# A change to a kernel

A Trainium2 kernel in Tile. Each change is traced through the code before it is run; then its result is given, and at the end why.

## The inputs

From the reference program:

~~~python
D_MODEL = 1024
BATCH = 1
SEQ = 1024
DEPTH = 1
CHUNK = 64
Q_BLOCK = 128
PLE_DIM = 256
ROPE_THETA = 10000.0
DA_HEADS = 4
DA_QK_DIM = 64
DA_V_DIM = 128
DA_QK_W = DA_HEADS * 2 * DA_QK_DIM
DA_V_W = DA_HEADS * DA_V_DIM
ML_HEADS = 4
ML_DIM = 128
ML_W = ML_HEADS * ML_DIM
ML_CONV = 4
D_FF = 2816
FF_CONV = 3
EPS = 1e-6
IN_SIZES = (DA_QK_W, DA_QK_W, DA_V_W, 2 * ML_W, ML_W, ML_W, 2 * ML_HEADS, D_MODEL, D_MODEL)
N_IN = DA_QK_W * 2 + DA_V_W + 2 * ML_W + ML_W + ML_W + 2 * ML_HEADS + 2 * D_MODEL
kernel_name = "diffattn_mlstm_gated_hybrid_block"
_first_inputs = setup_inputs
_narrow_inputs = setup_inputs
~~~

The reference program's inputs, by name, type and shape:

~~~text
x: float32 [1, 1024, 1024]
p: float32 [1, 1, 1024, 256]
norm1_g: float32 [1, 1024]
w_in: float32 [1, 1024, 5640]
b_if: float32 [1, 8]
conv_m_w: float32 [1, 4, 1024]
lam_q1: float32 [1, 64]
lam_k1: float32 [1, 64]
lam_q2: float32 [1, 64]
lam_k2: float32 [1, 64]
da_norm_g: float32 [1, 128]
ml_norm_g: float32 [1, 128]
w_ya: float32 [1, 512, 1024]
w_yb: float32 [1, 512, 1024]
w_o: float32 [1, 1024, 1024]
norm2_g: float32 [1, 1024]
w_up: float32 [1, 1024, 5632]
conv_f_w: float32 [1, 3, 2816]
conv_f_b: float32 [1, 2816]
w_down: float32 [1, 2816, 1024]
w_ple: float32 [1, 256, 1024]
w_pg: float32 [1, 1024, 1024]
final_g: float32 [1024]
~~~

## The kernel

This version passes the check below. Parts that the changes do not touch are left out, as marked.

~~~python
import itertools
import math
from contextlib import ExitStack
import numpy as np
import concourse.bass as bass
import concourse.tile as tile
from concourse import mybir
from concourse._compat import with_exitstack
F32 = mybir.dt.float32
F32R = mybir.dt.float32r
AF = mybir.ActivationFunctionType
ALU = mybir.AluOpType
AX = mybir.AxisListType
PSUM = bass.MemoryType.PSUM
DRAM = bass.MemoryType.DRAM
P = 128
D = 1024
S = 1024
HALF = 512
KD = D // P
NTB = S // P
H = 4
CHUNK = 64
PLE = 256
D_FF = 2816
NFF = D_FF // P
PLE_TOK = 384
PLE_CHUNKS = ((640, 1024), (256, 640), (0, 256))
FF_GROUPS = (4, 4, 3)
# ... lines 30 to 36 stand in the diff
LATE_O = True
LATE_D = True
WARM = 12
HI_ACT = (1, 3, 5)
SS_CUT = 6
LO_M = "DDDDDDD"
LO_O = "DDDDDDD"
LO_UP = "DDDDDDD"
LO_DOWN = "DDDDDDD"
EPS = 1e-6
LAM_INIT = 0.8 - 0.6 * math.exp(-0.3 * 0)
NEG = -3.0e38
MASKED = -1.0e30
T_Q, T_K, T_VA, T_QM, T_KM, T_VM, T_OM, T_GA, T_GB = 0, 4, 8, 12, 16, 20, 24, 28, 36
_VEC_COLS = {}
_vec_n = 0
for _name, _w in (
    ("g1", KD), ("g2", KD), ("gf", KD),
# ... lines 55 to 61 left out
def block_kernel(ctx: ExitStack, tc: tile.TileContext, a: dict, out: bass.AP):
    nc = tc.nc
    PE, ACT, DVE, POOL, SP = nc.tensor, nc.scalar, nc.vector, nc.gpsimd, nc.sync
    cst = ctx.enter_context(tc.tile_pool(name="cst", bufs=1))
    wp = ctx.enter_context(tc.tile_pool(name="wp", bufs=3))
    xp = ctx.enter_context(tc.tile_pool(name="xp", bufs=16))
    ps_ctx = ExitStack()
    pools = {}
    def psum_phase(tag, **bufs):
        ps_ctx.close()
        pools.clear()
        for kind, n in bufs.items():
            pools[kind] = ps_ctx.enter_context(tc.tile_pool(name=f"ps_{kind}_{tag}", bufs=n, space=PSUM))
    psum_phase("a", big=2, acc=2, mid=2)
    drp = ctx.enter_context(tc.tile_pool(name="drp", bufs=1, space=DRAM))
    vec = cst.tile([P, N_VEC], F32, tag="vec", name="vec")
    SP.dma_start(out=vec, in_=a["vecs"])
    ident = cst.tile([P, P], F32, tag="ident", name="ident")
    ones = cst.tile([P, P], F32, tag="ones", name="ones")
    DVE.memset(ones, 1.0)
    mhalf = cst.tile([P, NTB], F32, tag="mhalf", name="mhalf")
    DVE.memset(mhalf, -0.5)
    def v(name, i=0, n=1):
        lo = _VEC_COLS[name][0] + i
        return vec[:, lo:lo + n]
    def acc(name):
        return pools["acc"].tile([P, HALF], F32, tag="acc", name=name)
    def mid(name):
        if "mid" not in pools:
            return acc(name)
        return pools["mid"].tile([P, HALF], F32, tag="mid", name=name)
    def big(name):
        return pools["big"].tile([P, S], F32, tag="big", name=name)
# ... lines 95 to 97 left out
    def split(hi, lo, src, scale=None, lo_eng=None):
        if scale is None:
            ACT.activation(out=hi, in_=src, func=AF.Copy)
            (lo_eng or DVE).tensor_tensor(out=lo, in0=src, in1=hi.bitcast(F32), op=ALU.subtract)
        else:
            ACT.activation(out=hi, in_=src, func=AF.Copy, scale=scale)
            DVE.scalar_tensor_tensor(
                out=lo, in0=src, scalar=scale, in1=hi.bitcast(F32), op0=ALU.mult, op1=ALU.subtract)
    def load_w(dram, k0, k1, lo_eng=None):
        pieces = []
        for k in range(k0, k1, 4):
            n = min(4, k1 - k)
            wf = wp.tile([P, 4, P], F32, tag="wf", name="wf")[:, :n]
            wh = wp.tile([P, 4, P], F32R, tag="wh", name="wh")[:, :n]
            wl = wp.tile([P, 4, P], F32R, tag="wl", name="wl")[:, :n]
            SP.dma_start(out=wf, in_=dram[:, k:k + n, :])
            split(wh, wl, wf, lo_eng=lo_eng)
            pieces += [(wh[:, i], wl[:, i]) for i in range(n)]
        return pieces
    def cut(rhs, c):
        return [(xh[:, c], xl[:, c]) for xh, xl in rhs]
    def gemm_part(w, rhs, ps, first=True, last=True):
        n = len(w)
        for k in range(n):
            wh, wl = w[k]
            xh, xl = rhs[k]
            PE.matmul(ps, wh, xh, start=(first and k == 0), stop=False)
            PE.matmul(ps, wh, xl, start=False, stop=False)
            PE.matmul(ps, wl, xh, start=False, stop=(last and k == n - 1))
        return ps
    def gemm(w, rhs, name, evict, wide=False):
        pw = big(name) if wide else None
        for half in range(2):
            c = half_slice(half)
            evict(half, c, gemm_part(w, cut(rhs, c), pw[:, c] if wide else acc(name)))
    def rms_cols(ss, dst, tbs, name):
        pcol = mid(f"pcol_{name}")
        n = len(tbs)
        for i, tb in enumerate(tbs):
            for q, part in enumerate(ss):
                PE.matmul(pcol[:, i:i + 1], part[:, i * P:(i + 1) * P], ones[:, 0:1], start=(q == 0), stop=(q == len(ss) - 1))
        ms = cst.tile([P, NTB], F32, tag="rms_ms", name="ms")
        DVE.tensor_scalar(out=ms[:, :n], in0=pcol[:, :n], scalar1=1.0 / D, scalar2=EPS, op0=ALU.mult, op1=ALU.add)
        POOL.tensor_tensor(out=dst[:, tbs[0]:tbs[0] + n], in0=ms[:, :n], in1=mhalf[:, :n], op=ALU.pow)
    def rms_diag(cols, tbs, pbc):
        for i, tb in enumerate(tbs):
            dg = cst.tile([P, P], F32, tag="rms_dg", name="dg", bufs=2)
            DVE.tensor_scalar(out=dg, in0=ident, scalar1=cols[:, tb:tb + 1], scalar2=None, op0=ALU.mult)
            PE.matmul(pbc[:, i * P:(i + 1) * P], ones, dg, start=True, stop=True)
    def rms_bcast(cols, tbs, dst, name):
        for q in range(0, len(tbs), 4):
            pbc = mid(f"pbc_{name}")
            rms_diag(cols, tbs[q:q + 4], pbc)
            n = len(tbs[q:q + 4])
            ACT.activation(out=dst[:, q * P:(q + n) * P], in_=pbc[:, :n * P], func=AF.Copy)
# ... lines 153 to 158 stand in the diff
    first = {T_Q: [], T_K: []}
    xg = []
    with tc.tile_pool(name="ld", bufs=3) as ld:
        ss = [ld.tile([P, S], F32, tag=f"ss{q}", name="ss1", bufs=1) for q in range(2)]
        for k in range(KD):
            xt = ld.tile([P, S], F32, tag="xt", name="xt", bufs=6)
            SP.dma_start(out=xt, in_=a["xT"][k * P:(k + 1) * P, :])
            for t, k0 in {0: ((T_Q, 0), (T_K, 0)), 1: ((T_Q, 4),), 2: ((T_K, 4),)}.get(k, ()):
# ... lines 167 to 172 stand in the diff
                ACT.activation(out=hi, in_=xt, func=AF.Copy, scale=v("g1", k))
            else:
                DVE.tensor_scalar(out=hi, in0=xt, scalar1=v("g1", k), scalar2=None, op0=ALU.mult)
            DVE.scalar_tensor_tensor(out=lo, in0=xt, scalar=v("g1", k), in1=hi.bitcast(F32),
                                     op0=ALU.mult, op1=ALU.subtract)
            if k in (0, SS_CUT):
                ACT.activation(out=ss[k > 0], in_=xt, func=AF.Square)
            else:
                sq = ld.tile([P, S], F32, tag="sq", name="sq")
                ACT.activation(out=sq, in_=xt, func=AF.Square)
                part = ss[k > SS_CUT]
                DVE.tensor_tensor(out=part, in0=part, in1=sq, op=ALU.add)
            xg.append((hi, lo))
        ahead = {}
        for t in (T_Q, T_K):
            pw = big("ps_k") if t == T_K else None
            ahead[t] = [gemm_part(first[t], cut(xg, half_slice(half)),
                                  pw[:, half_slice(half)] if pw is not None else acc("ps_q"))
# ... lines 191 to 197 stand in the diff
            z_w[t] = load_w(a["w_in"][t], 0, KD)
    def z_tile(t, name, evict):
        if t in ahead:
            for half, ps in enumerate(ahead.pop(t)):
                evict(half, half_slice(half), ps)
            return
# ... lines 204 to 237 stand in the diff
    HS, XS, ES = "h", "X", "e"
    slot_pools = {XS: xp}
    def tt(eng, out, in0, in1, op):
        eng.tensor_tensor(out=out, in0=in0, in1=in1, op=op)
    def copy(out, ps):
        ACT.activation(out=out, in_=ps, func=AF.Copy)
    def slot_tile(tag, shape, name):
        return slot_pools[tag].tile(shape, F32R, tag=tag, name=name)
    def combo(tag, name):
        t = slot_tile(tag, [P, S], name)
        return t[:, H0], t[:, H1]
    def new_blocks(n=KD // 2):
        return {m: [None] * n for m in BLOCKS}
    def put(blocks, name, i, src, tag, lo_eng):
        blocks[name][i] = combo(tag, name)
        split(*blocks[name][i], src, lo_eng=lo_eng)
    def w_split(src, lo_eng):
        n = src.shape[1]
        wh = wp.tile([P, 4, P], F32R, tag="wh", name="wh")[:, :n]
        wl = wp.tile([P, 4, P], F32R, tag="wl", name="wl")[:, :n]
        split(wh, wl, src, lo_eng=lo_eng)
        return [(wh[:, k], wl[:, k]) for k in range(n)]
    def ws(n, name):
        return wp.tile([P, 4, P], F32, tag="wf", name=name)[:, :n]
    def left_operands(jobs):
        for src1, src2, n, engs, order in jobs:
            if src2 is None:
                for blk in order:
                    yield load_pre((src1, blk), n)
                continue
            def load(src):
                t = wr.tile([P, 4, P], F32, tag="wr", name="wr")[:, :n]
                SP.dma_start(out=t, in_=src)
# ... lines 271 to 276 left out
            for blk in order:
# ... lines 278 to 286 left out
                yield w_split(src, POOL if engs[BLOCKS_BY_USE.index(blk)] == "P" else DVE)
    left, w_queue = [], []
    def next_w():
        while len(w_queue) < 3:
            w_queue.append(next(left[0], None))
        return w_queue.pop(0)
    def start_products(jobs):
        left[:] = [left_operands(jobs)]
        w_queue[:] = [next(left[0]) for _ in range(2)]
    def products(blocks, order=BLOCKS_BY_USE):
        bank = {b: acc(b) for b in ("b2", "b3", "b4")}
        for blk in order:
# ... lines 299 to 302 left out
            for k in range(n):
                (wh, wl), (xh, xl) = w[k], rhs[k]
                PE.matmul(bank[b], wh, xh, start=(k == 0 and not more), stop=False, **kw)
                PE.matmul(bank[b], wh, xl, start=False, stop=False, **kw)
                PE.matmul(bank[b], wl, xh, start=False, stop=(k == n - 1), **kw)
            yield blk, bank[b]
    def normed_blocks(blocks, src, gain, norm=True):
        hs = []
        for i in range(KD):
            hs.append(xp.tile([P, S], F32, tag=XS, name="hs"))
            if src is None:
                SP.dma_start(out=hs[i], in_=a["xT"][i * P:(i + 1) * P, :])
        def normed(i, c):
            if not norm:
                if c == H0:
                    ACT.activation(out=hs[i][:, c], in_=src[i][:, c], func=AF.Copy, scale=v(gain, i))
# ... lines 319 to 321 left out
            DVE.scalar_tensor_tensor(out=hs[i][:, c], in0=(src or hs)[i][:, c], scalar=v(gain, i), in1=rstd[:, c],
# ... lines 323 to 343 left out
        def step_5():
            t4 = []
            for i in range(4):
                t4.append(wp.tile([P, HALF], F32, tag="wf", name="t4"))
# ... lines 348 to 357 left out
    def mlstm_gates(at):
        small = at.tile([P, HALF], F32, tag="sw", name="gsmall", bufs=1)
        wgf = small[:, 0:64].rearrange("p (k g) -> p k g", k=KD)
        SP.dma_start(out=wgf, in_=a["w_g"])
        wg = at.tile([P, S], F32R, tag="e", name="wg", bufs=4)
        POOL.memset(wg.bitcast(F32), 0.0)
        wg = wg.rearrange("p (k c) -> p k c", k=KD)
        split(wg[:, :, 0:8], wg[:, :, 8:16], wgf)
        g16 = at.tile([16, S], F32, tag="raw", name="g16", bufs=2)
        for half in range(2):
            c = half_slice(half)
            pgt = acc("pg")
            for k in range(KD):
                PE.matmul(pgt, wg[:, k, :], xg[k][0][:, c], start=(k == 0), stop=False)
                PE.matmul(pgt, wg[:, k, :], xg[k][1][:, c], start=False, stop=(k == KD - 1))
            ACT.activation(out=g16[:, c], in_=pgt[0:16, :], func=AF.Copy)
        pg = mid("pgT")
        for tb in range(NTB):
            PE.transpose(pg[:, tb * 16:(tb + 1) * 16], g16[:, tb * P:(tb + 1) * P], ident[0:16, 0:16])
        gl = small[:, 64:128].rearrange("p (t g) -> p t g", t=NTB)
        gc = small[:, 128:192].rearrange("p (g t) -> p g t", g=8)
        pgv = pg[:, :NTB * 16].rearrange("p (t g) -> p t g", t=NTB)
        ACT.activation(out=gl, in_=pgv[:, :, 8:16], func=AF.Copy)
        DVE.tensor_tensor(out=gl, in0=pgv[:, :, 0:8], in1=gl, op=ALU.add)
        DVE.tensor_tensor(
            out=gc, in0=gl.rearrange("p t g -> p g t"),
            in1=rcol.unsqueeze(1).to_broadcast([P, 8, NTB]), op=ALU.mult)
        rows_t = at.tile([32, S], F32, tag="raw", name="rows", bufs=2)
        rows = [rows_t[:, i * P:(i + 1) * P] for i in range(6)]
        gcf = small[:, 128:192]
        pr = mid("pr")
        PE.transpose(pr[0:32, 0:P], gcf[:, 0:32], ident)
        PE.transpose(pr[0:32, P:2 * P], gcf[:, 32:64], ident)
        ig, fx = rows[0], rows[1]
        DVE.tensor_scalar(out=ig, in0=pr[0:32, 0:P], scalar1=v("bi")[0:32], scalar2=None, op0=ALU.add)
        DVE.tensor_scalar(out=fx, in0=pr[0:32, P:2 * P], scalar1=v("bf")[0:32], scalar2=None, op0=ALU.add)
        y, z, z2, pz = rows[2:6]
        DVE.scalar_tensor_tensor(out=y, in0=fx, scalar=-1.0, in1=fx, op0=ALU.mult, op1=ALU.max)
        ACT.activation(out=y, in_=y, func=AF.Exp, scale=-1.0)
        DVE.tensor_scalar(out=z, in0=y, scalar1=2.0, scalar2=None, op0=ALU.add)
        DVE.reciprocal(out=z, in_=z)
        DVE.tensor_tensor(out=z, in0=z, in1=y, op=ALU.mult)
        DVE.tensor_tensor(out=z2, in0=z, in1=z, op=ALU.mult)
        DVE.tensor_scalar(out=pz, in0=z2, scalar1=1.0 / 15.0, scalar2=None, op0=ALU.mult)
        for d in (13, 11, 9, 7, 5, 3):
            DVE.scalar_tensor_tensor(out=pz, in0=pz, scalar=1.0 / d, in1=z2, op0=ALU.add, op1=ALU.mult)
        DVE.scalar_tensor_tensor(out=pz, in0=pz, scalar=1.0, in1=z, op0=ALU.add, op1=ALU.mult)
        DVE.tensor_scalar(out=fx, in0=fx, scalar1=0.0, scalar2=None, op0=ALU.min)
        DVE.scalar_tensor_tensor(out=fx, in0=pz, scalar=-2.0, in1=fx, op0=ALU.mult, op1=ALU.add)
        b, u, ml = rows[2], rows[0], rows[3]
        DVE.tensor_tensor_scan(out=b, data0=ones[0:32, :], data1=fx, initial=0.0, op0=ALU.mult, op1=ALU.add)
        DVE.tensor_tensor(out=u, in0=ig, in1=b, op=ALU.subtract)
        DVE.tensor_tensor_scan(out=ml, data0=u, data1=u, initial=NEG, op0=ALU.max, op1=ALU.max)
        pl = mid("pl")
        PE.transpose(pl[0:1, 0:32], ml[:, P - 1:P], ident[0:32, 0:32])
        PE.transpose(pl[0:1, 32:64], b[:, P - 1:P], ident[0:32, 0:32])
        el = small[0:1, 192:256]
        DVE.tensor_copy(out=el, in_=pl[0:1, 0:64])
        mp = rows_t[0:1, 6 * P:6 * P + 32]
        DVE.memset(mp, 0.0)
        for h in range(H):
            DVE.tensor_tensor_scan(
                out=mp[:, h * 8 + 1:h * 8 + 8], data0=el[:, h * 8:h * 8 + 7],
                data1=el[:, 32 + h * 8:32 + h * 8 + 7], initial=0.0, op0=ALU.max, op1=ALU.add)
        pc = mid("pc")
        PE.matmul(pc[0:32, 0:1], mp, ones[0:1, 0:1], start=True, stop=True)
        mpc = at.tile([32, 1], F32, tag="cc", name="mpc", bufs=3)
        DVE.tensor_copy(out=mpc, in_=pc[0:32, 0:1])
        nm_, bm, wi, em, wk = rows[4], rows[5], rows[1], rows[5], rows[2]
        DVE.tensor_scalar(out=nm_, in0=ml, scalar1=mpc, scalar2=-1.0, op0=ALU.max, op1=ALU.mult)
        DVE.tensor_tensor(out=bm, in0=b, in1=nm_, op=ALU.subtract)
        ACT.activation(out=wi, in_=nm_, func=AF.Exp, bias=mpc)
        ACT.activation(out=em, in_=bm, func=AF.Exp, scale=-1.0)
        ACT.activation(out=wk, in_=u, func=AF.Exp, bias=nm_[:, P - 1:P])
        SP.dma_start(out=bc_d[0], in_=nm_)
        SP.dma_start(out=bc_d[1], in_=wi)
        pt = mid("pt")
# ... lines 435 to 449 stand in the diff
        dram_tiles(*d) for d in (("ao", H), ("hm", H - 1), ("ya", KD), ("ga", KD), ("gb", KD)))
    def load_split_to(hi, lo, src, lo_eng):
        for c in (H0, H1):
            raw = lo[:, c].bitcast(F32)
            SP.dma_start(out=raw, in_=src[:, c])
            split(hi[:, c], lo[:, c], raw, lo_eng=lo_eng)
        return hi, lo
    ao_hl = []
    def ao_load(h, halves=(0, 1)):
        ao_hl.append([qk_tile(n) for n in ("hi", "lo")])
        for half in halves:
            c = half_slice(half)
            SP.dma_start(out=ao_hl[h][1][:, c].bitcast(F32), in_=ao_d[h][:, c])
    def ao_split(h, half):
        hi, lo = (t[:, half_slice(half)] for t in ao_hl[h])
        split(hi, lo, lo.bitcast(F32))
    pre_d = {}
    def load_pre(key, n):
        wh, wl = (wp.tile([P, 4, P], F32R, tag=t, name=t)[:, :n] for t in ("wh", "wl"))
        for q, t in enumerate((wh, wl)):
            SP.dma_start(out=t.bitcast(F32), in_=pre_d[key][:, q, :n])
        return [(wh[:, k], wl[:, k]) for k in range(n)]
    with tc.tile_pool(name="att", bufs=1) as at:
        sc_ = at.tile([P, 256], F32, tag="raw", name="lamv", bufs=2)
        SP.dma_start(out=sc_, in_=a["lam"].partition_broadcast(P))
        tab_c = at.tile([P, S], F32, tag="tabc", name="tab_c")
        tab_s = at.tile([P, S], F32, tag="tabs", name="tab_s")
        SP.dma_start(out=tab_c, in_=a["rope_c"])
        SP.dma_start(out=tab_s, in_=a["rope_s"])
        lp = at.tile([P, 2, 64], F32, tag="oh", name="lp", bufs=2)
        lr = at.tile([P, 2], F32, tag="lr", name="lr")
        lv = sc_.rearrange("p (m two d) -> p m two d", m=2, two=2)
        DVE.tensor_tensor(out=lp, in0=lv[:, :, 0, :], in1=lv[:, :, 1, :], op=ALU.mult)
        DVE.tensor_reduce(out=lr, in_=lp, axis=AX.X, op=ALU.add)
        ACT.activation(out=lr, in_=lr, func=AF.Exp)
        neglam = at.tile([P, 1], F32, tag="neglam", name="neglam")
        DVE.tensor_tensor(out=neglam, in0=lr[:, 1:2], in1=lr[:, 0:1], op=ALU.subtract)
        DVE.tensor_scalar(out=neglam, in0=neglam, scalar1=-LAM_INIT, scalar2=None, op0=ALU.add)
        def raw_tile(name="raw"):
            return at.tile([P, S], F32, tag="raw", name=name, bufs=2)
        UP, DN = slice(0, 64), slice(64, 128)
        def rope_evict(scale, split_parts):
            raw = raw_tile()
            def evict(half, c, ps):
                sw = at.tile([P, HALF], F32, tag="sw", name="sw", bufs=1)
                r = raw[:, c]
                DVE.scalar_tensor_tensor(out=r, in0=ps, scalar=scale, in1=rstd[:, c], op0=ALU.mult, op1=ALU.mult)
                for g in range(4):
                    o = g ^ 1
                    SP.dma_start(out=sw[g * 32:(g + 1) * 32, :], in_=raw[o * 32:(o + 1) * 32, c])
                DVE.tensor_tensor(out=r, in0=r, in1=tab_c[:, c], op=ALU.mult)
                DVE.tensor_tensor(out=sw, in0=sw, in1=tab_s[:, c], op=ALU.mult)
                DVE.tensor_tensor(out=r, in0=r, in1=sw, op=ALU.add)
                split_parts(raw, c)
            return evict
        qs, ks, vas = {}, {}, {}
        def make_q(h):
            qh, ql = qs[h] = qk_tile("qh"), qk_tile("ql")
            def parts(rt, c):
                split(qh[:, c], ql[:, c], rt[:, c])
            yield from z_tile(T_Q + h, "ps_q", rope_evict(0.125, parts))
        def make_k(h):
            kh, kl = ks[h] = qk_tile("kh"), qk_tile("kl")
# ... lines 513 to 526 stand in the diff
            def raw_of(src):
                t = tile_of()[:, :src.shape[1]]
                SP.dma_start(out=t, in_=src)
                return t
            def put_ahead(key, t):
                n = t.shape[1]
                hi = tile_of(F32R)[:, :n]
                split(hi, t.bitcast(F32R), t)
                pre_d[key] = drp.tile([P, 2, n, P], F32, tag="pre" + "_".join(map(str, key)), name="pre")
                for q, part in enumerate((hi.bitcast(F32), t)):
                    SP.dma_start(out=pre_d[key][:, q], in_=part)
            for name, n in (("w_ya", 4), ("w_yb", 4), ("w_ple", 2)):
                for j in range(KD):
                    put_ahead((name, j), raw_of(a[name][j][:, :n]))
                    yield
            for name, u1, u2 in (("w_up", a["w_up"][0], a["w_up"][NFF]),
                                 ("w_down", a["w_down"][0], a["w_down"][KD // 2])):
                A11, A12, A21, A22 = u1[:, :4], u1[:, 4:8], u2[:, :4], u2[:, 4:8]
                for blk, srcs in (("B11", (A11,)), ("T1", (A21, A22)), ("T2", (A21, A22, A11)), ("B21", (A12,)),
                                  ("T3", (A21, A11)), ("B22", (A21, A22, A11, A12)), ("T4", (A22,))):
                    t = raw_of(srcs[0])
                    for i, src in enumerate(srcs[1:]):
# ... lines 549 to 557 left out
                    yield
        def norm_tail(h, oh, s2, half):
# ... lines 560 to 563 left out
            po = mid("po")
            for i in range(4):
                PE.transpose(po[:, i * P:(i + 1) * P], oh[:, i, :], ident)
            if (h, half) == (H - 1, 1):
                hi, lo = (t[:, H1] for t in ao_hl[h])
                split(hi, lo, po, scale=v("gda"))
                return
            o = oh.rearrange("p a b -> p (a b)")
            ACT.activation(out=o, in_=po, func=AF.Copy, scale=v("gda"))
            SP.dma_start(out=ao_d[h][:, half_slice(half)], in_=o)
        tails = []
        acc4 = []
        if True:
            def weights(h, qb):
# ... lines 578 to 580 left out
                rs = at.tile([P, 2], F32, tag="rsum", name="rsum", bufs=3)
                nm = at.tile([P, 2], F32, tag="nmax", name="nmax", bufs=3)
                def scores(o, n0, n1):
                    terms = (qh, kh), (qh, kl), (ql, kh)
                    for i, (q_, k_) in enumerate(terms):
                        for m, r in enumerate((UP, DN)):
                            PE.matmul(o[m], q_[r, qc], k_[r, n0:n1], start=(i == 0), stop=(i == len(terms) - 1))
                def expo(m, e, s_):
                    ACT.activation(out=e, in_=s_, func=AF.Exp, bias=nm[:, m:m + 1], scale=1.0,
                                   accum_out=rs[:, m:m + 1])
                if nk <= HALF:
                    ps = big("ps_s").rearrange("p (m k) -> p m k", m=2)
# ... lines 593 to 595 left out
                    et = at.tile([P, S], F32, tag="e", name="e", bufs=4)
# ... lines 597 to 599 left out
                else:
                    pss, es = [big("ps_s") for _ in range(2)], []
# ... lines 602 to 604 left out
                    for m, ps in enumerate(pss):
                        DVE.memset(ps[0:CHUNK, nk - CHUNK:nk], NEG)
                        DVE.tensor_reduce(out=nm[:, m:m + 1], in_=ps[:, :nk], axis=AX.X, op=ALU.max, negate=True)
                        et = at.tile([P, S], F32, tag="e", name="e", bufs=4)
                        expo(m, et[:, :nk], ps[:, :nk])
                        es.append(et[:, :nk])
                return es, rs
            def transposed(es, rs, qb):
                rr = at.tile([P, 2], F32, tag="rr", name="rr", bufs=3)
                DVE.reciprocal(out=rr, in_=rs)
                cc = at.tile([P, 1], F32, tag="cc", name="cc", bufs=3)
# ... lines 616 to 618 left out
                wT = at.tile([P, S], F32, tag="wT", name="wT", bufs=2)
                for j0 in range(0, qb + 1, 4):
                    j1 = min(qb + 1, j0 + 4)
                    pt = mid("pt")
                    for j in range(j0, j1):
                        PE.transpose(pt[:, (j - j0) * P:(j - j0 + 1) * P], es[0][:, j * P:(j + 1) * P], ident)
                    ACT.activation(out=wT[:, j0 * P:j1 * P], in_=pt[:, :(j1 - j0) * P], func=AF.Copy)
                return es, rr, wT
            def values(h, qb, es, rr, wT):
                va = vas[h]
                pav = mid("pav")
                for j in range(qb + 1):
                    PE.matmul(pav[:, :P], wT[:, j * P:(j + 1) * P], va[:, j, :], start=(j == 0), stop=(j == qb))
                i = qb % 4
                if i == 0:
                    acc4[:] = [at.tile([P, 4, P], F32, tag="oh", name="oh", bufs=2),
                               at.tile([P, 4], F32, tag="s2", name="s2", bufs=2)]
                oh, s2 = acc4
                DVE.tensor_scalar(out=oh[:, i, :], in0=pav[:, :P], scalar1=rr[:, 0:1], scalar2=None, op0=ALU.mult)
                ACT.activation(out=es[0][:, 0:P], in_=oh[:, i, :], func=AF.Square, accum_out=s2[:, i:i + 1])
                if i == 3:
                    tails.append((h, oh, s2, qb // 4))
                if tails and i == 1:
                    norm_tail(*tails.pop())
# ... lines 643 to 653 stand in the diff
        for (h, qb), nxt in zip(blocks, blocks[1:] + [None]):
# ... lines 655 to 669 stand in the diff
                    ao_load(qb)
                elif qb < 6:
                    ao_split(qb // 2 - 1, qb % 2)
            w = w_next
        ao_load(H - 2)
        ao_load(H - 1, (0,))
        for _ in ahead_steps:
            pass
        pull(steps, 4)
        norm_tail(*tails.pop())
        for _ in steps:
            pass
        for h, half in ((H - 2, 0), (H - 2, 1), (H - 1, 0)):
            ao_split(h, half)
    psum_phase("m", acc=4, mid=4)
    hp = slot_pools[HS] = ctx.enter_context(tc.tile_pool(name="hp", bufs=12))
    wr = ctx.enter_context(tc.tile_pool(name="wr", bufs=5))
    zb = new_blocks()
    with tc.tile_pool(name="yp", bufs=4) as yp:
        def y_a(js, bank):
            ws = [load_pre(("w_ya", j), 4) for j in js]
            ps = [[bank("ps_ya") for _ in range(2)] for _ in js]
            for h in range(H):
                for w, banks in zip(ws, ps):
                    for half, ps_ in enumerate(banks):
                        gemm_part(w[h:h + 1], cut(ao_hl[h:h + 1], half_slice(half)), ps_, first=h == 0, last=h == H - 1)
            for j, banks in zip(js, ps):
                for half, ps_ in enumerate(banks):
                    t = yp.tile([P, HALF], F32, tag="yo", name="ya")
                    copy(t, ps_)
                    SP.dma_start(out=ya_d[j][:, half_slice(half)], in_=t)
        steps = normed_blocks(zb, None, "g1")
        y_a((0, 1), acc)
        steps[0]()
        steps[1]()
        for j in range(2, KD):
            y_a((j,), mid if j % 4 > 1 else acc)
            if j in (2, 3):
                steps[j]()
        steps[4]()
    aop_ctx.close()
    GATE_PAIRS = [(T_GA + 4, T_GA + 5), (T_GA + 6, T_GA + 7)] + [(T_GB + j, T_GB + j + 1) for j in range(0, KD, 2)]
    pair_jobs = [(T_QM, T_KM), GATE_PAIRS[0]]
    for h in range(H):
        pair_jobs.append((T_OM + h, T_GA + h))
        if h + 1 < H:
            pair_jobs.append((T_QM + h + 1, T_KM + h + 1))
        pair_jobs += GATE_PAIRS[h + 1:h + 2] if h + 1 < H else GATE_PAIRS[h + 1:]
    start_products([(a["w_in"][t1], a["w_in"][t2], 4, LO_M, BLOCKS_BY_USE) for t1, t2 in pair_jobs])
    hm_hl = [], []
    merged = new_blocks()
    mw_ctx = ExitStack()
    mw = mw_ctx.enter_context(tc.tile_pool(name="mw", bufs=4))
    mask = mw.tile([P, P], F32, tag="mask", name="mask", bufs=1)
    SP.dma_start(out=mask, in_=a["mask"])
    def work(name, w=S, dtype=F32):
        return mw.tile([P, w], dtype, tag="m", name=name)
    def s_tile(tag, bufs=1):
# ... lines 728 to 730 left out
        for blk, ps in products(blocks):
# ... lines 732 to 739 left out
    def make_qk(h):
        cvs = [mw.tile([P, S], F32, tag="cv", name="cv", bufs=3) for _ in range(2)]
# ... lines 742 to 770 left out
    def gate_out(t, half, val):
        c = half_slice(half)
        if t < T_GB:
            y = s_tile("sg", 2)
            SP.dma_start(out=y, in_=ya_d[t - T_GA][:, c])
            tt(DVE, val, val, y, ALU.mult)
        SP.dma_start(out=(ga_d[t - T_GA] if t < T_GB else gb_d[t - T_GB])[:, c], in_=val)
    def gate_pair(t1, t2, om=None):
        def ready(row, half, t):
            if row == 0 and om is not None:
# ... lines 781 to 786 left out
    def mlstm_head(h):
        v1 = v1s[h]
# ... lines 789 to 791 left out
        SP.dma_start(out=wb, in_=bc_d[1, g, :].rearrange("c t -> (c t)").partition_broadcast(P))
        dec = mw.tile([P, NTB], F32, tag="dec", name="dec", bufs=2)
        DVE.tensor_copy(out=dec, in_=wb.rearrange("p (c t) -> p c t", c=NTB)[:, :, P - 1])
        DVE.tensor_tensor(out=wb, in0=wb, in1=qT, op=ALU.mult)
        xb = work("xb")
        SP.dma_start(out=xb, in_=bc_d[0, g, :].rearrange("c t -> (c t)").partition_broadcast(P))
        xv = xb.rearrange("p (c t) -> p c t", c=NTB)
        DVE.tensor_tensor(out=xv, in0=xv, in1=mask.unsqueeze(1).to_broadcast([P, NTB, P]), op=ALU.add)
        for c in range(NTB):
            ACT.activation(out=xv[:, c, :], in_=xv[:, c, :], func=AF.Exp, bias=mg[:, 0, h * 8 + c:h * 8 + c + 1])
        kw = work("kw")
        for half in range(2):
            hs = half_slice(half)
            pS, pk = acc("pS"), acc("pk")
            for c in range(4):
                cs, cg = slice(c * P, (c + 1) * P), slice((4 * half + c) * P, (4 * half + c + 1) * P)
                PE.matmul(pS[:, cs], kT[:, cg], qT[:, cg], start=True, stop=True)
                PE.transpose(pk[:, cs], kT[:, cg], ident)
# ... lines 810 to 813 left out
        num = work("num", NTB * (P + 1)).rearrange("p (c e) -> p c e", c=NTB)
        C = None
        for c in range(NTB):
            cs = slice(c * P, (c + 1) * P)
            pn = mid("pn")
            PE.matmul(pn[:, :P + 1], xb[:, cs], v1[:, c, :], start=True, stop=(c == 0))
            if c:
                PE.matmul(pn[:, :P + 1], wb[:, cs], C, start=False, stop=True)
            ACT.activation(out=num[:, c, :], in_=pn[:, :P + 1], func=AF.Copy)
            if c < NTB - 1:
                pc = mid("pc")
                PE.matmul(pc[:, :P + 1], kw[:, cs], v1[:, c, :], start=True, stop=True)
# ... lines 826 to 832 left out
        def col(name):
            return mw.tile([P, NTB], F32, tag=name, name=name, bufs=2)
        rd, mu, var = col("rd"), col("mu"), col("var")
        DVE.scalar_tensor_tensor(out=rd, in0=num[:, :, P], scalar=-1.0, in1=num[:, :, P], op0=ALU.mult, op1=ALU.max)
        DVE.tensor_tensor(out=rd, in0=rd, in1=mg[:, 2, g], op=ALU.max)
        DVE.reciprocal(out=rd, in_=rd)
        DVE.tensor_reduce(out=mu, in_=num[:, :, 0:P], axis=AX.X, op=ALU.add)
        DVE.tensor_scalar(out=mu, in0=mu, scalar1=-1.0 / P, scalar2=None, op0=ALU.mult)
        DVE.tensor_tensor(out=num[:, :, 0:P], in0=num[:, :, 0:P],
                          in1=mu.unsqueeze(2).to_broadcast([P, NTB, P]), op=ALU.add)
        DVE.tensor_tensor(out=num[:, :, 0:P], in0=num[:, :, 0:P],
                           in1=rd.unsqueeze(2).to_broadcast([P, NTB, P]), op=ALU.mult)
        for c in range(NTB):
            ACT.activation(out=xb[:, c * P:(c + 1) * P], in_=num[:, c, 0:P], func=AF.Square, accum_out=var[:, c:c + 1])
        DVE.tensor_scalar(out=var, in0=var, scalar1=1.0 / P, scalar2=EPS, op0=ALU.mult, op1=ALU.add)
        POOL.tensor_tensor(out=var, in0=var, in1=mhalf, op=ALU.pow)
        DVE.tensor_tensor(out=num[:, :, 0:P], in0=num[:, :, 0:P],
                           in1=var.unsqueeze(2).to_broadcast([P, NTB, P]), op=ALU.mult)
        return num
    def mlstm_out(h, num):
        om = vmp.tile([P, NTB, P + 1], F32, tag="vm", name="om").rearrange("p a b -> p (a b)")[:, 0:S]
        gate_pair(T_OM + h, T_GA + h, om)
        for half in range(2):
            pt = mid("pt")
            for i in range(4):
                PE.transpose(pt[:, i * P:(i + 1) * P], num[:, half * 4 + i, 0:P], ident)
            c = half_slice(half)
            DVE.scalar_tensor_tensor(out=om[:, c], in0=pt, scalar=v("gml"), in1=om[:, c], op0=ALU.mult, op1=ALU.mult)
            if h < H - 1:
                SP.dma_start(out=hm_d[h][:, c], in_=om[:, c])
# ... lines 863 to 865 left out
    for h in range(H):
        num = mlstm_head(h)
        om = mlstm_out(h, num)
        if h + 1 < H:
            qks.append(make_qk(h + 1))
            gate_pair(*GATE_PAIRS[h + 1])
    for h in range(H - 1):
        hi = mw.tile([P, S], F32R, tag="cv", name="hmh", bufs=3)
        lo = vmp.tile([P, NTB, P + 1], F32R, tag="vm", name="hml").rearrange("p a b -> p (a b)")[:, 0:S]
        load_split_to(hi, lo, hm_d[h], DVE)
        for c, parts in zip((H0, H1), hm_hl):
            parts.append((hi[:, c], lo[:, c]))
    lo = work("hml", dtype=F32R)
    for c, parts in zip((H0, H1), hm_hl):
        hi = mw.tile([P, HALF], F32R, tag="sg", name="hmh", bufs=2)
        split(hi, lo[:, c], om[:, c], lo_eng=DVE)
        parts.append((hi, lo[:, c]))
    for pair in GATE_PAIRS[H:]:
        gate_pair(*pair)
# ... lines 885 to 887 left out
    def lo_eng(k):
        return POOL if (LO_YB, LO_YB_LAST)[n >= KD - 2][k] == "P" else DVE
    for n, j in enumerate(OUT_ORDER):
        i = j % 4
        m = work("mg")
        SP.dma_start(out=m, in_=gb_d[j])
        gs = [s_tile(t) for t in (("s1", "u2") if n % 2 == 0 else ("s5", "c"))]
        for half in range(2):
            SP.dma_start(out=gs[half], in_=ga_d[j][:, half_slice(half)])
# ... lines 897 to 899 left out
        def evict(half, c, ps):
            tt(DVE, m[:, c], ps, m[:, c], ALU.mult)
            tt(DVE, m[:, c], gs[half], m[:, c], ALU.add)
            if n % 2 == 0 and half == 0:
                put(merged, "B11", i, k1[:, H0], next(slots), lo_eng(0))
            elif n % 2 == 0:
                tt(DVE, k1[:, H0], k1[:, H1], k1[:, H0], ALU.subtract)
                put(merged, "T1", i, k1[:, H0], next(slots), lo_eng(1))
            elif half == 1:
                tt(DVE, k1[:, H0], k2[:, H1], k1[:, H0], ALU.subtract)
                put(merged, "T2", i, k1[:, H0], next(slots), lo_eng(2))
                tt(DVE, k1[:, H1], k2[:, H1], k1[:, H1], ALU.subtract)
                put(merged, "T3", i, k1[:, H1], next(slots), lo_eng(3))
                put(merged, "B22", i, k2[:, H1], next(slots), lo_eng(4))
                if last:
                    tt(DVE, k1[:, H0], k2[:, H0], k1[:, H0], ALU.subtract)
                    put(merged, "T4", i, k1[:, H0], next(slots), lo_eng(6))
            else:
                put(merged, "B21", i, k2[:, H0], next(slots), lo_eng(5))
                if not last:
                    tt(DVE, k1[:, H0], k2[:, H0], k1[:, H0], ALU.subtract)
                    put(merged, "T4", i, k1[:, H0], next(slots), lo_eng(6))
        last = LATE_O and n == KD - 1
        w = load_pre(("w_yb", j), 4)
        if n == KD - 1:
            start_products([(a["w_o"][j], a["w_o"][j + 4], 4, LO_O, o_order(j)) for j in range(KD // 2)])
        for half in (1, 0) if n % 2 and not last else (0, 1):
            evict(half, half_slice(half), gemm_part(w, hm_hl[half], acc("ps_yb")))
    mw_ctx.close()
    vmp_ctx.close()
    xr = ctx.enter_context(tc.tile_pool(name="xr", bufs=6))
    xr0 = ctx.enter_context(tc.tile_pool(name="xr0", bufs=2, side="right"))
    x1 = [None] * KD
    ff_ctx = ExitStack()
    ff = ff_ctx.enter_context(tc.tile_pool(name="ff", bufs=2, side="right"))
    ss2 = ff.tile([P, S], F32, tag="ac", name="ss2", bufs=3)
    def half_of(tag, bufs=2, dtype=F32):
# ... lines 937 to 943 left out
    for j in range(KD // 2):
        for q in (j, j + 4):
            x1[q] = (xr if j else xr0).tile([P, S], F32, tag="x1", name="x1")
            SP.dma_start(out=x1[q], in_=a["xT"][q * P:(q + 1) * P, :])
        for blk, ps in products(merged, o_order(j)):
# ... lines 949 to 959 left out
        if j == 1:
            tags = (("s1", 1), ("u2", 1)), (("s5", 2), ("s5", 2))
            for k in range(PLE // P):
                ph.append([])
                for half in range(2):
                    if k == 0:
                        hi, lo = (half_of(*t, dtype=F32R) for t in tags[half])
                    else:
                        t = ff.tile([P, S], F32R, tag="ac", name="ph", bufs=3)
                        hi, lo = t[:, H0], t[:, H1]
                    t = wp.tile([P, HALF], F32, tag="wf", name="pf")
                    SP.dma_start(out=t, in_=a["pT"][k * P:(k + 1) * P, half_slice(half)])
                    split(hi, lo, t)
                    ph[k].append((hi, lo))
    pd = [drp.tile([P, S], F32, tag=f"pd{j}", name=f"pd{j}") for j in range(PLE_EARLY)]
# ... lines 975 to 979 left out
    for n, f0 in zip(FF_GROUPS, f0s):
        jobs += [(a["w_down"][j][:, f0:f0 + 2 * n, :], a["w_down"][j + KD // 2][:, f0:f0 + 2 * n, :], n, LO_DOWN, down_order(j, f0))
                 if j or f0 else ("w_down", None, n, LO_DOWN, down_order(j, f0)) for j in range(KD // 2)]
    def ple_early(j):
# ... lines 984 to 986 left out
        for half in range(2):
            ps = gemm_part(w, [p[half] for p in ph], acc("ps_p"))
            t = wr.tile([P, HALF], F32, tag="wr", name="pp")
            copy(t, ps)
            SP.dma_start(out=pd[j][:, half_slice(half)], in_=t)
            yield
    gd = [{m: drp.tile([P, HALF], F32, tag=f"gd{i}{m}", name=f"gd{i}{m}") for m in BLOCKS} for i in range(NFF // 2)]
    def up_pair(t, ff, rest, after):
        ac = ff.tile([P, S], F32, tag="ac", name="ac", bufs=3)
        ar0 = ff.tile([P, 2 + HALF], F32, tag="ar", name="ar0")
        ar1 = ff.tile([P, 2 + HALF], F32, tag="ar", name="ar1")
        def conv(half, ar):
            o = ac[:, half_slice(half)]
            ACT.activation(out=o, in_=ar[:, 2:], func=AF.Identity, scale=v("cf", t * 3 + 2), bias=v("cb", t))
# ... lines 1001 to 1006 left out
        for blk, ps in products(hb):
# ... lines 1008 to 1011 left out
            elif blk == "T2":
                copy(u2, ps)
                while rest:
                    rest.pop()()
            elif blk == "B21":
                tt(DVE, ar0[:, 2:], ps, s1, ALU.add)
                tt(DVE, ar0[:, 2:], ar0[:, 2:], rstd[:, H0], ALU.mult)
            elif blk == "T3":
                tt(DVE, s5, ps, s5, ALU.add)
            elif blk == "B22":
                tt(DVE, ar1[:, 2:], ps, u2, ALU.add)
                tt(DVE, ar1[:, 2:], ar1[:, 2:], rstd[:, H1], ALU.mult)
# ... lines 1024 to 1026 left out
        def finish(part=None):
# ... lines 1028 to 1034 left out
            tt(DVE, ac, ac, rstd, ALU.mult)
            g = gd[t // 2]
            def store(m, src):
                SP.dma_start(out=g[m], in_=src)
            if t % 2 == 0:
# ... lines 1040 to 1042 left out
                even.append(ac)
            else:
                p = even.pop()
# ... lines 1046 to 1053 left out
        rest.append(finish)
# ... lines 1055 to 1058 left out
    def build(gi, m):
        for k in range(FF_GROUPS[gi]):
            hi, lo = gblocks[gi][m][k] = combo(group_slots[gi].pop(0), m)
            raw = lo.bitcast(F32)
            SP.dma_start(out=raw, in_=gd[f0s[gi] // 2 + k][m])
            split(hi, lo, raw, lo_eng=DVE)
    even, rest = [], []
    early = itertools.chain(*(ple_early(j) for j in range(PLE_EARLY)))
    hb = new_blocks()
    steps = normed_blocks(hb, x1, "g2", norm=False)
    next(early)
    steps[0]()
    rms_cols([ss2], rcol, ALL_TB, "n2")
    steps[1]()
    for _ in range(2):
        next(early)
    rms_bcast(rcol, ALL_TB, rstd, "n2")
    steps[2]()
    for _ in early:
        pass
    for t in range(NFF):
        if t == 0:
            up_pair(t, ff, rest, lambda m: dict(zip(("B11", "T1"), steps[3:])).get(m, lambda: None)())
# ... lines 1082 to 1086 left out
    x2 = [None] * KD
    def split_x2(j, half):
        c = half_slice(half)
        if x2[j] is None:
            x2[j] = [slot_tile(x2_slots.pop(0), [P, S], "x2") for _ in range(2)]
# ... lines 1092 to 1095 left out
        for blk, ps in products(gblocks[gi], down_order(j, f0s[gi])):
# ... lines 1097 to 1111 left out
    with tc.tile_pool(name="fin", bufs=2) as fp:
        def load_wpg(j):
            hi, lo = (slot_tile(wpg_slots.pop(0), [P, KD, P], "wpg") for _ in range(2))
            for k in range(0, KD, 4):
                wf = wp.tile([P, 4, P], F32, tag="wf", name="wf")
# ... lines 1117 to 1161 left out
        for _ in pending:
# ... lines 1163 to 1175 left out
def _layout(inp):
    f = {k: np.asarray(x) for k, x in inp.items()}
    w_in = f["w_in"][0]
# ... lines 1179 to 1184 left out
    def put(name, arr):
        lo, hi = _VEC_COLS[name]
# ... lines 1187 to 1207 left out
        "w_in": _tiles(w_main),
# ... lines 1209 to 1231 left out
~~~

## The check

Each version is built for the chip and then run in the instruction-level simulator with its race detector on. The run must end, and the outputs must be finite and agree with the reference within bounds. A version can fail by a data race, a semaphore race, a deadlock, NaN or inf, wrong values, a read of memory that it has not written, or a refusal by the build. The simulator fills memory that was never written with NaN and refuses most reads of bytes that still belong to an earlier tile. Tile gives a tile its slot at its first write; tiles of one tag take their slots in the order in which the code first writes them, while other ready work may be reordered; a deadlock over slots is found when the kernel is built.

## Change 1, to the kernel above

~~~diff
--- before.py
+++ after.py
@@ -30,7 +30,7 @@
 PLE_EARLY = 8
 OUT_ORDER = (0, 4, 1, 5, 2, 6, 3, 7)
 Z_STEP = 2
-PULLS = (1, 2, 0)
+PULLS = ((2, 2, 0), (1, 2, 0), (1, 2, 0), (1, 1, 0))
 PULL_START = 2
 LO_YB = "DDDDDDD"
 LO_YB_LAST = "DDDDDDD"
@@ -153,6 +153,47 @@
     ALL_TB = list(range(NTB))
     rstd = cst.tile([P, S], F32, tag="rstd", name="rstd1")
     rcol = cst.tile([P, NTB], F32, tag="rcol", name="rcol")
+    vmp_ctx = ExitStack()
+    vmp = vmp_ctx.enter_context(tc.tile_pool(name="vmp", bufs=4, side="right"))
+    v1s = []
+    aop_ctx = ExitStack()
+    NQK = 8
+    qkp = aop_ctx.enter_context(tc.tile_pool(name="qkp", bufs=NQK, side="right"))
+    def qk_tile(name):
+        return qkp.tile([P, S], F32R, tag="qk", name=name)
+    v_w = {}
+    def vm_tile():
+        return vmp.tile([P, 2, 4, P], F32R, tag="vm", name="vw")
+    def v_load(t, place1=vm_tile, place2=vm_tile):
+        v_w[t] = []
+        for k, place in ((0, place1), (4, place2)):
+            hi, lo = place(), place()
+            for i in range(2):
+                wf = wp.tile([P, 4, P], F32, tag="wf", name="wf")
+                SP.dma_start(out=wf, in_=a["w_in"][t + i][:, k:k + 4, :])
+                split(hi[:, i], lo[:, i], wf)
+            v_w[t].append((hi, lo))
+    def v_pair(t, name, outs, wide=False):
+        w = v_w.pop(t)
+        for tb in range(NTB):
+            if not wide:
+                ps = acc(name)[:, 0:2 * P]
+            else:
+                if tb % 4 == 0:
+                    pw = big(name)
+                ps = pw[:, tb % 4 * 2 * P:(tb % 4 + 1) * 2 * P]
+            ps3 = ps.rearrange("p (a b) -> p a b", a=2)
+            for k in range(KD):
+                hi, lo = (q[:, :, k % 4] for q in w[k // 4])
+                xh, xl = (q[:, tb * P:(tb + 1) * P] for q in xg[k])
+                PE.matmul(ps3, xh, hi, start=(k == 0), stop=False)
+                PE.matmul(ps3, xh, lo, start=False, stop=False)
+                PE.matmul(ps3, xl, hi, start=False, stop=(k == KD - 1))
+                if k == 3:
+                    yield
+            for i, out_ in enumerate(outs(tb)):
+                ACT.activation(out=out_, in_=ps[:, i * P:(i + 1) * P], func=AF.Copy, scale=rcol[:, tb:tb + 1])
+            yield
     warm = mid("warm")
     for _ in range(WARM):
         PE.matmul(warm[:, :P], ones, ones, start=True, stop=True)
@@ -167,6 +208,8 @@
                 first[t] += load_w(a["w_in"][t], k0, k0 + 4, lo_eng=DVE)
             if k == 3:
                 SP.dma_start(out=ident, in_=a["ident"])
+            if k == 7:
+                v_load(T_VA)
             hi = xp.tile([P, S], F32R, tag="X", name="xh")
             lo = xp.tile([P, S], F32R, tag="X", name="xl")
             if k in HI_ACT:
@@ -191,7 +234,7 @@
                         for half in range(2)]
         rms_cols(ss, rcol, ALL_TB, "n1")
         rms_bcast(rcol, ALL_TB, rstd, "n1")
-    z_order = [T_VA] + [t + h for h in range(1, H) for t in (T_Q, T_K, T_VA)] + [T_VM + h for h in range(H)]
+    z_order = [t + h for h in range(1, H) for t in (T_Q, T_K)]
     z_w = {}
     def load_z(t):
         if t in z_order and t not in z_w:
@@ -204,34 +247,17 @@
         load_z(t)
         w = z_w.pop(t)
         z_order.remove(t)
-        wide = big(name) if t == T_VA else None
         for half in range(2):
             if half and z_order:
                 load_z(z_order[0])
             c = half_slice(half)
-            ps = acc(name) if wide is None else wide[:, c]
+            ps = acc(name)
             for k in range(0, KD, Z_STEP):
                 last = k + Z_STEP == KD
                 gemm_part(w[k:k + Z_STEP], cut(xg[k:k + Z_STEP], c), ps, first=k == 0, last=last)
                 if last:
                     evict(half, c, ps)
                 yield
-    def tok_tile(t, tmp, tk, name):
-        later = []
-        def evict(half, c, ps):
-            fm = tmp()
-            DVE.tensor_tensor(out=fm[:, c], in0=ps, in1=rstd[:, c], op=ALU.mult)
-            later.append((half, fm))
-        for _ in z_tile(t, f"ps_{name}", evict):
-            yield
-            while later:
-                half, fm = later.pop()
-                pt = mid("pt")
-                for i in range(4):
-                    PE.transpose(pt[:, i * P:(i + 1) * P], fm[:, (half * 4 + i) * P:(half * 4 + i + 1) * P], ident)
-                ACT.activation(
-                    out=tk[:, half * 4:half * 4 + 4, 0:P],
-                    in_=pt.rearrange("p (a b) -> p a b", a=4), func=AF.Copy)
     BLOCKS_BY_USE = ("B11", "T1", "T2", "B21", "T3", "B22", "T4")
     BLOCKS_BY_BUILD = ("B11", "T1", "B21", "T2", "B22", "T3", "T4")
     BLOCKS = ("B11", "T1", "T2", "B21", "T3", "B22", "T4")
@@ -435,15 +461,7 @@
         for i, r in enumerate((u, wk, em)):
             PE.transpose(pt[:, i * 32:(i + 1) * 32], r, ident[0:32, 0:32])
         ACT.activation(out=mg.rearrange("p a b -> p (a b)"), in_=pt[:, 0:96], func=AF.Copy)
-    vmp_ctx = ExitStack()
-    vmp = vmp_ctx.enter_context(tc.tile_pool(name="vmp", bufs=4, side="right"))
-    v1s = []
-    aop_ctx = ExitStack()
-    NQK = 8
-    qkp = aop_ctx.enter_context(tc.tile_pool(name="qkp", bufs=NQK, side="right"))
-    def qk_tile(name):
-        return qkp.tile([P, S], F32R, tag="qk", name=name)
-    PRE = 4
+    PRE = 2
     def dram_tiles(name, n):
         return [drp.tile([P, S], F32, tag=f"{name}{j}", name=f"{name}{j}") for j in range(n)]
     ao_d, hm_d, ya_d, ga_d, gb_d = (
@@ -513,14 +531,26 @@
             def parts(rt, c):
                 split(kh[:, c], kl[:, c], rt[:, c])
             yield from z_tile(T_K + h, "ps_k", rope_evict(1.0, parts))
-        def make_va(h):
-            vas[h] = at.tile([P, NTB, P], F32, tag="va", name="va", bufs=4)
-            yield from tok_tile(T_VA + h, raw_tile, vas[h], "va")
+        def make_va(h, wide=False):
+            for i in range(2):
+                vas[h + i] = at.tile([P, NTB, P], F32, tag="va", name="va", bufs=5)
+            yield from v_pair(T_VA + h, "ps_va", lambda tb: [vas[h + i][:, tb, :] for i in range(2)], wide)
+        def va_place():
+            return at.tile([P, 2, 4, P], F32R, tag="va", name="vw", bufs=5)
+        def raw_place():
+            return at.tile([P, 2, 4, P], F32R, tag="raw", name="vw", bufs=2)
         def make_v1(h):
-            v1 = vmp.tile([P, NTB, P + 1], F32, tag="vm", name="v1")
-            v1s.append(v1)
-            yield from tok_tile(T_VM + h, raw_tile, v1, "v1")
-            DVE.memset(v1[:, :, P:P + 1], 1.0)
+            for _ in range(2):
+                v1s.append(vmp.tile([P, NTB, P + 1], F32, tag="vm", name="v1"))
+            pair = v1s[h:h + 2]
+            yield from v_pair(T_VM + h, "ps_v1", lambda tb: [v1[:, tb, 0:P] for v1 in pair])
+            for v1 in pair:
+                DVE.memset(v1[:, :, P:P + 1], 1.0)
+        def with_v(steps, at_, t, *places):
+            for i, _ in enumerate(steps):
+                if i == at_:
+                    v_load(t, *places)
+                yield
         def split_ahead():
             def tile_of(dt=F32):
                 return at.tile([P, 4, P], dt, tag="pr", name="pr", bufs=PRE)
@@ -643,11 +673,15 @@
         def pull(steps, n=1):
             for _ in range(n):
                 next(steps, None)
-        for steps in (make_q(0), make_k(0), make_va(0)):
+        load_z(z_order[0])
+        for steps in (make_q(0), make_k(0), make_va(0, True)):
             for _ in steps:
                 pass
+        v1_first = make_v1(0)
         steps = itertools.chain(
-            *(make(h) for h in range(1, H) for make in (make_q, make_k, make_va)), *(make_v1(h) for h in range(H)))
+            make_q(1), with_v(make_k(1), 0, T_VA + 2), make_va(2),
+            make_q(2), with_v(make_k(2), 4, T_VM, vm_tile, va_place), itertools.islice(v1_first, 8),
+            make_q(3), make_k(3), v1_first, itertools.repeat(None, 4), make_v1(2))
         blocks = [(h, qb) for h in range(H) for qb in range(NTB)]
         w = None
         ahead_steps = split_ahead()
@@ -655,15 +689,16 @@
             if qb == 0:
                 if h == H - 1:
                     mlstm_gates(at)
+                    v_load(T_VM + 2, va_place, raw_place)
             if w is None:
                 pull(steps, PULL_START)
                 w = weights(h, qb)
             w_next = weights(*nxt) if nxt else None
-            pull(steps, PULLS[0])
+            pull(steps, PULLS[h][0])
             t = transposed(*w, qb)
-            pull(steps, PULLS[1])
+            pull(steps, PULLS[h][1])
             values(h, qb, *t)
-            pull(steps, PULLS[2])
+            pull(steps, PULLS[h][2])
             pull(ahead_steps, 1 + (qb % 4 == 3))
             if h == H - 1:
                 if qb < 2:
~~~

### Trace

1. The diff, hunk by hunk.
 - `PULLS` becomes four triples, indexed by `h`.
 - `vmp` (tag `vm`, 4 slots) and `qkp` (8 slots), both right side, open before `ld`. New: `vm_tile`, `v_load`, `v_pair`, `v_w`.
 - At `k == 7` in the `ld` loop, `v_load(T_VA)` is added: 4 `wf` and 4 `vm` tiles.
 - `z_order` keeps only T_Q and T_K of heads 1 to 3. `tok_tile` and the wide branch of `z_tile` go.
 - `PRE` goes from 4 to 2 (tag `pr`); tag `va` from 4 to 5 slots.
 - `make_va` and `make_v1` now make two heads each, token-major. New: `va_place`, `raw_place`, `with_v`.
 - `load_z(z_order[0])` is called explicitly, the step chain is new, and `v_load(T_VM + 2, va_place, raw_place)` follows `mlstm_gates`.

2. Arithmetic of `v_pair`. `w_in[t]` holds [p, k, m], loaded by `w_in"][t + i][:, k:k + 4, :]` into `hi[:, i]`, shape [P,4,P]. The operand `q[:, :, k % 4]` is [P,2,P], step 512 elements between heads, 256 moving columns. The stationary operand is `xh` [128, 128 tokens]. The product is tokens × (2 heads × 128), the transpose of the old result, as `va[:, j, :]` wants. Both operands are F32R, as in `gemm_part`. The old scale was `rstd` along the free axis; now it is `scale=rcol[:, tb:tb + 1]`, one value per token partition. `rms_cols(ss, rcol, ALL_TB, "n1")` writes it before any `v_pair` runs, and the next write, "n2", comes after all of them. The values agree.

3. PSUM groups. Narrow: one `acc` tile per `tb`, 256 columns in one bank. Wide: `pw` has 4 KiB, two banks; `tb % 4` = 0,1 lie in bank 0 and 2,3 in bank 1. Can the `start` of tb 1 harm tb 0? The Trainium skill's PSUM page says `first_mm` clears the bank's bits and not its data, and tb 0's chain of 24 matmuls has ended by then. ACT's read of tb 0 precedes tb 1's matmul in the code, in the same tile and bank, so Tile orders the two engines there. No bank holds two open groups.

4. Steps per generator. `z_tile` yields 2 × 4 = 8; `v_pair` yields twice per `tb`, 16. Cumulative: q1 1-8, k1 9-16, va2 17-32, q2 33-40, k2 41-48, first half of v1 49-56 (tb 0 to 3), q3 57-64, k3 65-72, second half 73-80, four Nones 81-84, v1(2) 85-100.
 Pulls: 2 at the start, 4 per block in head 0 (34 at its end), 3 in head 1 (58), 3 in head 2 (82), 2 in head 3 (98), then 4 and the drain loop.

5. Is anything used before it is made? `weights(1,0)` is called in block (0,7) at pull 30; q1/k1 end at 16. `weights(2,0)` in (1,7) at 55; q2/k2 end at 48. `weights(3,0)` in (2,7) at 79; k3 ends at 72. `vas[2]` and `vas[3]` are complete by 32, before head 2. `v_w` keys: T_VA loaded in `ld`; T_VA+2 at pull 9, popped at 17; T_VM at pull 45 (item index 4 of k2), popped at 49; T_VM+2 at block (3,0), where 82 pulls are done, popped at 85. Every pop finds its key. `v1s` gets 0,1 at pull 49 and 2,3 at pull 85, and `v1s[h:h + 2]` picks the right pair. The ones column is set by `DVE.memset(v1[:, :, P:P + 1], 1.0)` after the last yield: at pull 81 for the first pair, and by pull 101 for the second.

6. Slots of `vm` (4). T_VA takes 4, all read in `make_va(0, True)`, which is drained before the blocks. T_VA+2 takes 4 at pull 9, read to 32. T_VM takes 2 at 45; `v1s` 0 and 1 take 2 at 50: four live. The two weights end at 79, and `v1s` 2 and 3 take them at 86. Each waiter's releasing instructions precede it in the code. The later `om` tile follows `mlstm_head(0)`, which frees `v1s[0]`.

7. Slots of `va` (5). `vas` 0 to 3 take four; at pull 45 two weight tiles come. One has the free slot, and the other needs `vas[0]`, last read by `values(0, 7)`. Pull 45 lies in block (1,3), after that. At (3,0) two more are needed: `vas[1]`, `vas[2]` and both T_VM pieces are finished, only `vas[3]` lives. Does a [P,2,4,P] F32R tile fit? 4096 bytes, the same as [P,8,128] F32.

8. Slots of `raw` (2). `mlstm_gates` uses both for `g16` and `rows_t`; `raw_place` asks for two after it. All reads of the rows (among them the `bc_d` stores and the three transposes in `pt`) come earlier in the code. The last rope ends at pull 72 and `make_v1` no longer takes a raw tile, so nothing later competes.

9. `acc` at `mlstm_gates`: the two `pg` tiles are used one after the other, and each needs a free slot. With 82 pulls done the chain is within `itertools.repeat(None, 4)`, so no accumulation is open. At the first q/k the two `ps_q` tiles of `ahead` are consumed by `make_q(0)` before any other `acc`. For the wide case `make_k(0)` has evicted the `ps_k` big tile, so both big slots come free.

10. `wf` (3 slots) in `ld`. The four first q/k pieces contend for three `wh` slots: the K piece at k0=4 waits in its `wf` slot until the Q products free `wh`. Can `v_load(T_VA)` be stuck behind it? Its four `wf` tiles go through the other two slots, and its splits write free `vm` tiles. Q's products depend on `xg`, not on these splits; after them the K piece proceeds. Closed. In the blocks, Q3's load at k2 half 1 holds at most one `wf` waiting for k2's first piece; the T_VM splits of pull 45 need only free slots, so they pass too.

11. `qk` (8 slots). q2's tiles begin at pull 33, in (0,7), when `weights(0,7)` is already written; q3's at 57 in (1,7), after `weights(1,7)`. `ao_load(0)` and `ao_load(1)` in head 3 take head 2's four. No cycle.

12. `pr` with 2 slots. A single source needs `t` and `hi`: two live, `lo` being written in place by `split(hi, t.bitcast(F32R), t)`. For `T2` and `B22` the sums stand in left-out lines 549 to 557. A source tile folded into `t` before the next load keeps two live; a third live tile would stop the build. The printed `t = raw_of(srcs[0])` and the loop over `srcs[1:]` suggest folding one at a time; the rest is unseen.

13. Space. `att` changes by +4096 (`va`) and −2 × 2048 (`pr`): zero. During `ld`, `vmp` and `qkp` are now open as well, but `ld` holds 8 + 24 + 12 = 44 KiB, while `att` beside the same pools holds about 70 KiB. The peak does not move. Right-side nesting, `vmp` then `qkp`, is unchanged.

14. Weighing. Slots, banks, keys and shapes all close. The riskiest new accesses are the weight tiles in borrowed `va` and `raw` slots; `itertools.repeat(None, 4)` and the call's place after `mlstm_gates(at)` close those. The remaining doubt is `PRE = 2` against unseen lines. The forecast is a pass.

Verdict before the run: it passes the check (chance of passing: 86 in 100).

### Result

The version passed the check.

## Why change 1 passed

A near version was refused by the build:

~~~text
ValueError: Not enough space for pool "att" with 66.5 kb per partition, max_allocated=0 in MemoryType.SB. There was 54.65625 kb per partition left
  Pool allocated at kernel.py:491
  line 1261, in kernel: block_kernel(tc, aps, out)
~~~

From that version to this one (the hunks that bear on the fault; 4 others are left out):

~~~diff
--- before.py
+++ after.py
@@ -162,17 +162,16 @@
     def qk_tile(name):
         return qkp.tile([P, S], F32R, tag="qk", name=name)
-    vw_ctx = ExitStack()
-    vwp = vw_ctx.enter_context(tc.tile_pool(name="vwp", bufs=4, side="right"))
     v_w = {}
-    def v_load(t):
+    def vm_tile():
+        return vmp.tile([P, 2, 4, P], F32R, tag="vm", name="vw")
+    def v_load(t, place1=vm_tile, place2=vm_tile):
         v_w[t] = []
-        for k in (0, 4):
-            hi, lo = (vwp.tile([P, 4, 2, P], F32R, tag="vw", name=n) for n in ("vwh", "vwl"))
+        for k, place in ((0, place1), (4, place2)):
+            hi, lo = place(), place()
             for i in range(2):
-                SP.dma_start(out=lo[:, :, i].bitcast(F32), in_=a["w_in"][t + i][:, k:k + 4, :])
+                wf = wp.tile([P, 4, P], F32, tag="wf", name="wf")
+                SP.dma_start(out=wf, in_=a["w_in"][t + i][:, k:k + 4, :])
+                split(hi[:, i], lo[:, i], wf)
             v_w[t].append((hi, lo))
-    def v_split(t):
-        for hi, lo in v_w[t]:
-            split(hi, lo, lo.bitcast(F32))
     def v_pair(t, name, outs, wide=False):
         w = v_w.pop(t)
@@ -535,6 +534,10 @@
         def make_va(h, wide=False):
             for i in range(2):
-                vas[h + i] = at.tile([P, NTB, P], F32, tag="va", name="va", bufs=4)
+                vas[h + i] = at.tile([P, NTB, P], F32, tag="va", name="va", bufs=5)
             yield from v_pair(T_VA + h, "ps_va", lambda tb: [vas[h + i][:, tb, :] for i in range(2)], wide)
+        def va_place():
+            return at.tile([P, 2, 4, P], F32R, tag="va", name="vw", bufs=5)
+        def raw_place():
+            return at.tile([P, 2, 4, P], F32R, tag="raw", name="vw", bufs=2)
         def make_v1(h):
             for _ in range(2):
@@ -678,6 +680,7 @@
         v1_first = make_v1(0)
         steps = itertools.chain(
-            with_v(make_q(1), 3, T_VA + 2), make_va(2), with_v(make_k(1), 3, T_VM),
-            make_q(2), make_k(2), v1_first, with_v(make_q(3), 3, T_VM + 2), make_k(3), make_v1(2))
+            make_q(1), with_v(make_k(1), 0, T_VA + 2), make_va(2),
+            make_q(2), with_v(make_k(2), 4, T_VM, vm_tile, va_place), itertools.islice(v1_first, 8),
+            make_q(3), make_k(3), v1_first, itertools.repeat(None, 4), make_v1(2))
         blocks = [(h, qb) for h in range(H) for qb in range(NTB)]
         w = None
@@ -687,4 +690,5 @@
                 if h == H - 1:
                     mlstm_gates(at)
+                    v_load(T_VM + 2, va_place, raw_place)
             if w is None:
                 pull(steps, PULL_START)
@@ -713,5 +717,4 @@
         for h, half in ((H - 2, 0), (H - 2, 1), (H - 1, 0)):
             ao_split(h, half)
-    vw_ctx.close()
     psum_phase("m", acc=4, mid=4)
     hp = slot_pools[HS] = ctx.enter_context(tc.tile_pool(name="hp", bufs=12))
~~~

The tightest spot is SBUF space while `att` is open. The message gives the near version's `att` as 66.5 KiB, with 54.65625 KiB left.

That version kept the value weights in a pool of their own: `vwp`, `bufs=4`, tiles `[P, 4, 2, P]` of 4096 bytes, 16 KiB in all. It stayed open until `vw_ctx.close()`, after `att`. The shortfall was 11.84375 KiB.

The passing version has no such pool. `vm_tile` puts the weights into the four `vm` slots that `vmp` reserves anyway, and `va_place` and `raw_place` borrow slots of `att`. The one added slot is `va` with `bufs=5`, 4 KiB.

So `att` needs 66.5 + 4 = 70.5 KiB and finds 54.65625 + 16 = 70.65625 KiB: 160 bytes to spare. The deciding rule, that pools open together must fit in one partition, comes from the message.

Borrowing is safe only if the slots fall free. `itertools.islice(v1_first, 8)` ends on a closed accumulation. The T_VM+2 load, `v_load(T_VM + 2, va_place, raw_place)`, comes after `mlstm_gates(at)`, whose `g16` and `rows` use both `raw` slots, and `itertools.repeat(None, 4)` keeps `make_v1(2)` from popping those weights before they are loaded.

On a chip. No chip run of this version is shown, and a pass in the simulator leaves that open.

The trace in hindsight. The forecast was right. Step 13 decided the space question: one more `va` slot (4096 bytes) against two fewer `pr` slots (2 × 2048) leaves `att` unchanged. It did not form the total, so it did not show how narrow the fit is, 160 bytes. Steps 6 to 8 closed the borrowed slots; the recounted pulls 34, 58, 82 and 98 hold, as does pull 45 in block (1,3). Step 12 rested on left-out lines and a guess about folding sources one at a time; the pass settles that `PRE = 2` builds.

To carry over. When a change stages data beside a nearly full pool, add the bytes of every pool open at that moment; if it borrows slots of an existing tag instead, trace that the earlier tenants' last reads come before the borrower's first write.
